# A change to a kernel

A Trainium2 kernel in raw Bass. Each change is traced through the code before it is run; then its result is given, and at the end why.

## The inputs

From the reference program:

~~~python
D_MODEL = 1024
BATCH = 1
SEQ = 256
DEPTH = 2
GRID_W = 64
CTX_LEN = 256
NORM_EPS = 1e-6
ROPE_BASE = 10000.0
Q_BLOCK = 128
MLA_HEADS = 6
MLA_Q_RANK = 256
MLA_KV_RANK = 128
MLA_NOPE = 64
MLA_ROPE = 32
MLA_V = 64
MLA_WIDTH = MLA_HEADS * MLA_V
MLA_SCALE = (MLA_NOPE + MLA_ROPE) ** -0.5
SWA_HEADS = 6
SWA_KV_HEADS = 2
SWA_REP = SWA_HEADS // SWA_KV_HEADS
SWA_HEAD_DIM = 64
SWA_WINDOW = 128
SWA_WIDTH = SWA_HEADS * SWA_HEAD_DIM
SWA_SCALE = SWA_HEAD_DIM ** -0.5
CONV_CH = 256
CONV_K = 3
MIX_WIDTH = MLA_WIDTH + SWA_WIDTH + CONV_CH
IN_SPLITS = (MLA_Q_RANK, MLA_KV_RANK, MLA_ROPE, SWA_WIDTH, SWA_KV_HEADS * SWA_HEAD_DIM, SWA_KV_HEADS * SWA_HEAD_DIM, CONV_CH, CONV_CH, CONV_CH)
IN_WIDTH = sum(IN_SPLITS)
N_EXPERTS = 16
EXPERT_FF = 512
EC_CAPACITY_FACTOR = 2
N_MOD = 6
HEAD_DIM = 64
N_HEADS = 4
MIX_WIDTH_2 = N_HEADS * HEAD_DIM
N_BRANCH = 4
MASK_VALUE = -1e30
SB_QBLOCK = 128
RWKV_DECAY_LORA = 64
RWKV_AAA_LORA = 64
RWKV_MV_LORA = 32
RWKV_GATE_LORA = 128
def setup_inputs(seed=0):
    out = dict(first_inputs(seed))
    for name, value in second_inputs(seed + 1).items():
        if name != "x":
            out[name + "_2"] = value
    return out
def setup_inputs(seed=0):
    import zlib
    import numpy as np
    out = dict(_drawn_inputs(seed))
    spreads = {}
    factors = {'norm1_g': 2.764,
     'mla_q_norm_g': 8.0,
     'mla_kv_norm_g': 8.0,
     'swa_sink': 64.0,
     'norm2_g': 3.036,
     'rwkv_k_k_2': 6.447,
     'rwkv_gn_w_2': 6.118,
     'rwkv_gn_b_2': 6.445,
     'rwkv_v0_2': 5.288,
     'hgrn_gn_g_2': 6.519,
     'norm2_g_2': 2.851,
     'final_g_2': 8.002}
    for name, (base, spread) in spreads.items():
        noise = np.random.default_rng([zlib.crc32(name.encode()), seed]).standard_normal(out[name].shape)
        drawn = base * np.exp(spread * noise) if base else spread * noise
        out[name] = jnp.asarray(drawn.astype(out[name].dtype))
    for name, factor in factors.items():
        out[name] = (out[name] * factor).astype(out[name].dtype)
    return out
~~~

## The kernel

This version passes the check below. Parts that the changes do not touch are left out, as marked.

~~~python
import numpy as np
import concourse.bass as bass
from concourse import mybir
from contextlib import ExitStack
F32 = mybir.dt.float32
U32 = mybir.dt.uint32
ALU = mybir.AluOpType
ACT = mybir.ActivationFunctionType
AX = mybir.AxisListType.X
P = 128
D = 1024
KD = D // P
S = 256
# ... lines 14 to 16 left out
L = 2
H1 = 6
NE, CAP, FF = 16, 32, 512
# ... lines 20 to 26 left out
def constants():
    cols, at, width = ([], []), {}, [0, 0]
    def put(name, a, first=False):
        a = np.asarray(a, np.float32)
        full = np.zeros((P, a.shape[1]), np.float32)
        full[:a.shape[0]] = a
        cols[first].append(full)
        at[name] = (first, width[first], a.shape[1])
        width[first] += a.shape[1]
# ... lines 36 to 49 left out
    put("seg", np.tile((i > 0)[None, :], (P, 4)))
# ... lines 51 to 70 left out
    put("cos_swa", np.tile(c, (4, 1)), True)
    put("sin_swa", np.tile(s, (4, 1)), True)
# ... lines 73 to 87 left out
    zero = np.concatenate([s, s, np.zeros((48, S))])
    put("cos_moba", np.concatenate([one, one]))
    put("sin_moba", np.concatenate([zero, zero]))
    put("rot_moba", rot(P, (0, 64), 8))
    e = np.zeros((32, 8, P), np.float32)
    for sg in range(8):
# ... lines 94 to 99 stand in the diff
CONST, CONST_AT, (N_BOTH, N_FIRST) = constants()
VECS = [
# ... lines 102 to 107 left out
class Book:
    def __init__(self):
# ... lines 110 to 127 stand in the diff
        return s, 1
# ... lines 129 to 135 stand in the diff
        kind, n = self.book.old.get(("join", self.engine, tag)) or ("chain", 0)
        return (self.sem(kind), n) if n else None
def program(nc, A, out, book, dbg=None, stop=None, RING=3):
    ctx = ExitStack()
    with ctx:
        def sb(name, n):
            return ctx.enter_context(nc.sbuf_tensor(name, [P, n], F32))
        def sem(name):
            return ctx.enter_context(nc.semaphore(name))
        tensor, scalar, vector = (Signals(n, nc, ctx, book) for n in ("tensor", "scalar", "vector"))
        loaded = [sem(f"slot_loaded_{i}") for i in range(RING)]
        const_loaded, small_loaded, stored = (sem(n) for n in ("const_loaded", "small_loaded", "stored"))
        V, SC, PE = nc.vector, nc.scalar, nc.tensor
# ... lines 149 to 153 left out
        mods = sb("mods", 2 * 96)[:, :].rearrange("p (l m s) -> p l m s", l=L, s=2)
        stat = sb("stat", 160)
# ... lines 156 to 161 left out
        AR1 = 16384
        n_first = N_FIRST + L * (2 * 576 + 768 + KD * NE + 12)
        AR = max(AR1 + n_first, 25096)
        arena = sb("arena", AR)
        o = AR1
        cst1 = arena[:, o:o + N_FIRST]
        o += N_FIRST
        uq = arena[:, o:o + L * 1152].rearrange("p (l k n) -> p l k n", l=L, k=2)
        o += L * 1152
        ukv = arena[:, o:o + L * 768].rearrange("p (l n) -> p l n", l=L)
        o += L * 768
# ... lines 173 to 178 stand in the diff
            return (cst1 if first else cst)[:, a:a + n]
        ident, ones = C("ident"), C("ones")
# ... lines 181 to 191 left out
        def mm(o, lhsT, rhs, k, n):
            return PE.matmul(o, lhsT, rhs, start=(k == 0), stop=(k == n - 1))
# ... lines 194 to 197 left out
        def take(pe, *key):
            if key[0] == "hgrn_scores":
                b = 6 + key[-1]
            else:
                b = turn[0] % rotating[0]
                turn[0] += 1
            if holder[b]:
                pe.wait_ge(*got(*holder[b]))
            holder[b] = key
            book.new[("bank",) + key] = b
            return banks[b]
        def bank(*key):
            return banks[book.old.get(("bank",) + key, 0)]
        def join(me, eng, tag):
            me.close(tag)
            for s in (tensor, scalar, vector):
                value = s.closed(tag)
                if value:
                    eng.wait_ge(*value)
        stream, used = [], {}
# ... lines 218 to 221 left out
        ADA_LATE = 12
# ... lines 223 to 256 left out
        def slot(n):
            src, k, w = stream[n]
            return ring[:, n % RING * SLOT:n % RING * SLOT + k * w].rearrange("p (k n) -> p k n", k=k)
        at = [0]
        def next_weights(pe):
            n = at[0]
            at[0] += 1
            pe.wait_ge(loaded[n % RING], 16 * (n // RING + 1))
            return slot(n)
        def chunk_read():
            book.new[("used", at[0] - 1)] = tensor.last
# ... lines 268 to 274 stand in the diff
                b = take(pe, "turned", s)
                PE.transpose(b[:, 0:n], stage[0:n, s, :], ident[0:n, 0:n]).then_inc(*tensor.mark("turned", s))
            b = take(pe, "sinks")
            mm(b[:, 0:12], ones[0:1, :], sink_row[:, 0:12], 0, 1).then_inc(*tensor.mark("sinks"))
            for s in range(2):
                for k in range(KD):
                    b = take(pe, "streams", s, k)
                    for j in range(2):
# ... lines 283 to 288 stand in the diff
                V.tensor_copy(dst, bank("turned", s)[:, 0:n]).then_inc(*vector.mark("turned", s))
            V.memset(sinkb, NEG).then_inc(*vector.mark("chain"))
            dve.wait_ge(*vector.now("chain"))
            dve.wait_ge(*tensor.at("sinks"))
            V.tensor_copy(sinkb[:, :, 6:12], bank("sinks")[:, 0:12].rearrange("p (l n) -> p l n", l=L))\
             .then_inc(*vector.mark("sinks"))
            for k in range(KD):
                dve.wait_ge(*tensor.at("streams", 0, k))
# ... lines 297 to 314 stand in the diff
                            vec[:, l * 48 + 4 * i:l * 48 + 4 * i + 4].unsqueeze(2).broadcast_to((P, 4, 2)), ALU.add)\
             .then_inc(*vector.mark("mods", l, i))
# ... lines 317 to 351 left out
        def project_tensor(pe, w, c0, n, T, key, parts=None):
# ... lines 353 to 356 left out
            last.then_inc(*tensor.mark(*key))
        def out_vector(dve, dst, src, *key):
            dve.wait_ge(*tensor.at(*key))
            V.tensor_copy(dst, src).then_inc(*vector.mark(*key))
        def out_scalar(act, dst, src, *key, func=ACT.Copy, **kw):
            act.wait_ge(*tensor.at(*key))
            SC.activation(dst, src, func, **kw).then_inc(*scalar.mark(*key))
        def rotate_tensor(pe, q, rot, K, key):
            b = take(pe, *key)
            mm(b[K, 0:S], rot, q, 0, 1).then_inc(*tensor.mark(*key))
# ... lines 367 to 372 left out
        def attend_tensor(pe, heads, prob, probT, tag, between=None):
            def scores(i):
                q, keys, nk = heads[i][0:3]
                for j in range(2):
                    b = take(pe, "scores", tag, i, j)
                    mm(b[:, 0:nk], q(j), keys, 0, 1).then_inc(*tensor.mark("scores", tag, i, j))
            def values(i):
                nk, vals, parts = heads[i][2:5]
                n = nk // P
                for j in range(2):
                    pe.wait_ge(*vector.at("probs", tag, i, j))
                    b = take(pe, "turned_probs", tag, i, j)
                    for k in range(n):
                        last = PE.transpose(b[:, k * P:(k + 1) * P], prob[i % 2][:, j, k * P:(k + 1) * P], ident)
                    last.then_inc(*tensor.mark("turned_probs", tag, i, j))
                b = take(pe, "attended", tag, i)
                for j in range(2):
                    pe.wait_ge(*got("turned_probs", tag, i, j))
                for k in range(n):
                    last = mm(b[parts, 0:S], vals(k), probT[i % 2][:, k, :], k, n)
                last.then_inc(*tensor.mark("attended", tag, i))
            for i in range(len(heads) + 1):
                if i < len(heads):
                    scores(i)
                if between:
                    between(i)
                if i:
                    values(i - 1)
        def attend_vector(dve, heads, prob, probT, tag, between=None):
            def stats(i):
                nk, mask, sink, scale = heads[i][2], heads[i][6], heads[i][7], heads[i][8]
                mx, nm, es = (stat[:, 32 + 8 * (i % 2) + 2 * n:34 + 8 * (i % 2) + 2 * n] for n in range(3))
# ... lines 405 to 437 left out
        def attend_scalar(act, heads, prob, probT, tag, between=None):
            def exps(i):
                nk, scale = heads[i][2], heads[i][8]
                nm, es, sm = (stat[:, 32 + 8 * (i % 2) + 2 * n:34 + 8 * (i % 2) + 2 * n] for n in (1, 2, 3))
                act.wait_ge(*vector.at("maxima", tag, i))
                if i >= 2:
                    act.wait_ge(*tensor.at("turned_probs", tag, i - 2, 1))
                for j in range(2):
                    SC.activation(prob[i % 2][:, j, 0:nk], bank("scores", tag, i, j)[:, 0:nk], ACT.Exp,
                                  bias=nm[:, j:j + 1], scale=scale, accum_out=sm[:, j:j + 1])\
                      .then_inc(*scalar.mark("scores", tag, i, j))
                SC.activation(es, es, ACT.Exp).then_inc(*scalar.mark("sink", tag, i))
            def outs(i):
                nk, parts, dst = heads[i][2], heads[i][4], heads[i][5]
                n = nk // P
                out_scalar(act, probT[i % 2][:, 0:n, 0:P],
                           bank("turned_probs", tag, i, 0)[:, 0:n * P].rearrange("p (k q) -> p k q", k=n),
                           "turned_probs", tag, i, 0)
                out_scalar(act, dst, bank("attended", tag, i)[parts, 0:S], "attended", tag, i)
            for i in range(len(heads) + 1):
                if i < len(heads):
                    exps(i)
                if between:
                    between(i)
                if i:
                    outs(i - 1)
        bcu, k96, cv = tiles(0, 6, 512), tiles(0, 6, 512), tiles(3072, 2, 512)
        swaq, kd, q96, vall = tiles(4096, 3, 512), tiles(5632, 2, 512), tiles(6656, 6, 512), tiles(9728, 4, 512)
        prob1 = [tiles(11776, 2, 512), tiles(12800, 2, 512)]
        probT1 = [tiles(13824, 4, 256), tiles(14848, 4, 256)]
# ... lines 468 to 481 left out
        def head_list(l, s):
            k0, nk = (0, T2) if s == 0 else (S, S)
            window = C("window").rearrange("p (a t) -> p a t", a=2)
            heads = []
            for hd in range(12):
                o = 64 * (hd % 2)
                parts = slice(o, o + 64)
                if hd < 6:
                    q = lambda j, hd=hd: q96[0:96, hd, s * S + j * P:s * S + j * P + P]
                    keys = k96[0:96, hd, k0:k0 + nk]
                    vals = lambda k, hd=hd: vall[:, k + 2 * s, 64 * hd:64 * hd + 64]
                else:
                    q = lambda j, hd=hd, parts=parts: swaq[parts, hd // 2 - 3, s * S + j * P:s * S + j * P + P]
                    keys = kd[parts, (hd - 6) // 3, k0:k0 + nk]
                    vals = lambda k, hd=hd: vall[:, k + 2 * s, 384 + 64 * ((hd - 6) // 3):448 + 64 * ((hd - 6) // 3)]
                heads.append((q, keys, nk, vals, parts, mix[parts, hd // 2, s * S:(s + 1) * S],
                              window if hd >= 6 and s == 0 else None, sinkb[:, l, hd:hd + 1],
                              MLA_SCALE if hd < 6 else HEAD_SCALE))
            return heads
        ROT_MLA = (C("rot_mla")[0:96, 0:96], C("cos_mla")[0:96, :], C("sin_mla")[0:96, :])
        def hybrid_tensor(pe, l):
# ... lines 503 to 514 left out
            last.then_inc(*tensor.mark("values", l))
            for g in range(2):
                b = take(pe, "keys", l, g)
                mm(b[:, :], C(f"dup{g}"), swak[:, 0, :], 0, 1).then_inc(*tensor.mark("keys", l, g))
                b = take(pe, "keys_rot", l, g)
                mm(b[:, 0:S], C(f"duprot{g}"), swak[:, 0, 0:S], 0, 1).then_inc(*tensor.mark("keys_rot", l, g))
# ... lines 521 to 529 left out
            pe.wait_ge(*vector.at("latent", l, "q"))
            for i in range(H1):
# ... lines 532 to 534 left out
                last.then_inc(*tensor.mark("q96", l, i))
            pe.wait_ge(*vector.at("latent", l, "kv"))
            for i in range(H1):
                b = take(pe, "k96", l, i)
                mm(b[LO, :], ukv[:, l, 128 * i:128 * i + 64], ckv[:, 0, :], 0, 1).then_inc(*tensor.mark("k96", l, i))
# ... lines 540 to 542 left out
                mm(b[:, 0:384], ckv[:, 0, j * P:(j + 1) * P], wv, 0, 1).then_inc(*tensor.mark("v_mla", l, j))
            for i in range(H1):
# ... lines 545 to 552 stand in the diff
                join(tensor, pe, ("ctx_done", l))
            for i in range(2):
                w = next_weights(pe)
# ... lines 556 to 562 left out
        def hybrid_vector(dve, l):
            TQ = T2 if l < L - 1 else S
            NS = TQ // S
# ... lines 566 to 591 left out
            for g in range(2):
                a, r = bank("keys", l, g), bank("keys_rot", l, g)
                dve.wait_ge(*tensor.at("keys", l, g))
                link(dve, V.tensor_tensor(kd[:, g, 0:S], a[:, 0:S], C("cos_swa"), ALU.mult))
                V.tensor_copy(kd[:, g, S:T2], a[:, S:T2]).then_inc(*vector.mark("keys", l, g))
# ... lines 597 to 602 left out
            for name, src, n, T, gname in (("q", cq, 2, TQ, "mla_q_norm_g"), ("kv", ckv, 1, T2, "mla_kv_norm_g")):
# ... lines 604 to 607 left out
                for i in range(n):
                    V.scalar_tensor_tensor(src[:, i, 0:T], src[:, i, 0:T], vc(gname, n * l + i), rstd[:, 0:T],
                                           ALU.mult, ALU.mult).then_inc(*vector.mark("latent", l, name))
                dve.wait_ge(*vector.now("latent"))
            for i in range(0, H1, 2):
                out_vector(dve, q96[0:96, i, 0:TQ], bank("q96", l, i)[0:96, 0:TQ], "q96", l, i)
            for i in range(0, H1, 2):
                out_vector(dve, k96[LO, i, :], bank("k96", l, i)[LO, :], "k96", l, i)
            for j in range(0, 4, 2):
                out_vector(dve, vall[:, j, 0:384], bank("v_mla", l, j)[:, 0:384], "v_mla", l, j)
            for i in range(H1):
                dve.wait_ge(*got("q96", l, i))
# ... lines 620 to 626 stand in the diff
                join(vector, dve, ("ctx_done", l))
            for d in range(KD):
                dve.wait_ge(*tensor.at("out", l, d))
                for s in range(NS):
                    xs = x[:, d, s * S:(s + 1) * S]
                    V.scalar_tensor_tensor(xs, bank("out", l, d)[:, s * S:(s + 1) * S], mods[:, l, 16 + d, s:s + 1], xs,
                                           ALU.mult, ALU.add).then_inc(*vector.mark("out", l, d))
            join(vector, dve, ("mixed", l))
        def hybrid_scalar(act, l):
# ... lines 636 to 650 left out
            for i in range(1, H1, 2):
                out_scalar(act, k96[LO, i, :], bank("k96", l, i)[LO, :], "k96", l, i)
            for j in range(1, 4, 2):
                out_scalar(act, vall[:, j, 0:384], bank("v_mla", l, j)[:, 0:384], "v_mla", l, j)
            act.wait_ge(*vector.at("rot", l, "kr"))
# ... lines 656 to 662 stand in the diff
                attend_scalar(act, head_list(l, 1), prob1, probT1, ("ctx", l))
                join(scalar, act, ("ctx_done", l))
            join(scalar, act, ("mixed", l))
        xg = arena[:, 0:8192].rearrange("p (k e c) -> p k e c", k=KD, e=NE)
        htok = arena[:, 8192:12288].rearrange("p (j d) -> p j d", j=4)
        sel = arena[:, 12288:14336].rearrange("p (s j e c) -> p s j e c", s=2, j=2, e=NE)
        aff = arena[:, 14336:14400].rearrange("p (j s e) -> p j s e", j=2, s=2)
        posT = arena[:, 14400:14464].rearrange("p (j s e) -> p j s e", j=2, s=2)
        affT, work, pos = (arena[0:32, 14464 + 256 * i:14720 + 256 * i] for i in range(3))
# ... lines 672 to 681 stand in the diff
            T, CS = NS * S, NS * CAP
            norm_tensor(pe, T, ("n2", l))
# ... lines 684 to 691 left out
            for j in range(2 * NS):
                for half in range(2):
# ... lines 694 to 696 left out
                    last.then_inc(*tensor.mark("htok", l, j, half))
            pe.wait_ge(*vector.at("aff", l))
# ... lines 699 to 701 left out
            last.then_inc(*tensor.mark("affT", l))
            pe.wait_ge(*vector.at("pos", l))
# ... lines 704 to 706 left out
            last.then_inc(*tensor.mark("posT", l))
            pe.wait_ge(*scalar.at("htok", l, 2 * NS - 1, 1))
            for s in range(NS):
                pe.wait_ge(*vector.at("sel", l, s, 1))
                for k in range(KD):
# ... lines 712 to 714 left out
                    last.then_inc(*tensor.mark("xg", l, s, k))
            for s in range(NS):
                for g in range(4):
                    sp = C("spread")[0:32, (4 * s + g) * P:(4 * s + g + 1) * P]
                    b = take(pe, "slot_of", l, s, g)
                    mm(b[:, 0:S], sp, pos, 0, 1).then_inc(*tensor.mark("slot_of", l, s, g))
                    b = take(pe, "weight_of", l, s, g)
                    mm(b[:, 0:S], sp, affT, 0, 1).then_inc(*tensor.mark("weight_of", l, s, g))
            join(tensor, pe, ("gathered", l))
            n0 = expert_chunk[l]
            assert at[0] == n0
# ... lines 726 to 749 stand in the diff
            for b in range(8):
                holder[b] = None
            for s in range(NS):
                for d in range(KD):
                    b = take(pe, "scattered", l, s, d)
                    for g in range(4):
                        last = mm(b[:, 0:S], yst[:, s, g, d * P:(d + 1) * P], scat[:, s, g, :], g, 4)
                    last.then_inc(*tensor.mark("scattered", l, s, d))
            join(tensor, pe, ("moe", l))
        def moe_vector(dve, l):
            NS = 2 if l < L - 1 else 1
            CS = NS * CAP
# ... lines 762 to 774 left out
            for s in range(NS):
# ... lines 776 to 779 left out
                V.tensor_tensor(a, a, mx[:, :, s:s + 1].broadcast_to((P, 2, NE)), ALU.mult).then_inc(*vector.mark("aff", l))
            dve.wait_ge(*tensor.at("affT", l))
            V.tensor_copy(affT, bank("affT", l)[0:32, 0:S]).then_inc(*vector.mark("chain"))
            V.tensor_copy(work, bank("affT", l)[0:32, 0:S]).then_inc(*vector.mark("affT", l))
            dve.wait_ge(*vector.now("affT"))
# ... lines 785 to 789 left out
            V.tensor_tensor(pos, pos, work, ALU.mult).then_inc(*vector.mark("pos", l))
            out_vector(dve, posT.rearrange("p j s e -> p (j s e)"), bank("posT", l)[:, 0:64], "posT", l)
            dve.wait_ge(*vector.now("posT"))
            for s in range(NS):
                for j in range(2):
                    V.tensor_tensor(sel[:, s, j], posT[:, j, s, :].unsqueeze(2).broadcast_to((P, NE, CAP)),
                                    C("slots").unsqueeze(1).broadcast_to((P, NE, CAP)), ALU.is_equal)\
                     .then_inc(*vector.mark("sel", l, s, j))
# ... lines 798 to 801 left out
            dve.wait_ge(*tensor.at("xg", l, NS - 1, KD - 1))
# ... lines 803 to 811 left out
            join(vector, dve, ("gathered", l))
# ... lines 813 to 827 stand in the diff
                    dve.wait_ge(*tensor.at("scattered", l, s, d))
                    xs = x[:, d, s * S:(s + 1) * S]
                    V.scalar_tensor_tensor(xs, bank("scattered", l, s, d)[:, 0:S], mods[:, l, 40 + d, s:s + 1], xs,
                                           ALU.mult, ALU.add).then_inc(*vector.mark("scattered", l, s, d))
            join(vector, dve, ("moe", l))
        def moe_scalar(act, l):
            NS = 2 if l < L - 1 else 1
            CS = NS * CAP
            norm_scalar(act, NS * S, ("n2", l))
            for s in range(NS):
                a = aff[:, :, s, :]
                act.wait_ge(vector.sem("router"), book.old.get(("vector", "shifted", l, s), 1))
# ... lines 840 to 843 left out
            for s in range(NS):
                for k in range(1, KD, 2):
                    out_scalar(act, xg[:, k, :, s * CAP:(s + 1) * CAP],
                               bank("xg", l, s, k)[:, :].rearrange("p (e c) -> p e c", e=NE), "xg", l, s, k)
            join(scalar, act, ("gathered", l))
            with act.Fori(0, NE // 4) as g:
# ... lines 850 to 864 stand in the diff
            a = arena[:, o:o + n]
            o += n
# ... lines 867 to 870 left out
        ys = [chan() for _ in range(4)]
# ... lines 872 to 882 left out
        NT, AkT, RbT, RkT, Tm, TT, Xm = (place(1024) for _ in range(7))
# ... lines 884 to 890 left out
        def turn_tensor(pe, src, *key):
# ... lines 892 to 895 left out
            last.then_inc(*tensor.mark(*key))
        def halves(b):
            return b[:, :].rearrange("p (j c) -> p j c", j=2)
        def head_sum_tensor(pe, src, *key):
            b = take(pe, *key)
            mm(b[:, :], C("heads"), src, 0, 1).then_inc(*tensor.mark(*key))
# ... lines 902 to 953 left out
        def moba_heads():
            causal = C("causal").rearrange("p (a t) -> p a t", a=2)
            heads = []
# ... lines 957 to 1043 left out
        def hgrn_vector(dve, l):
# ... lines 1045 to 1071 left out
            for lev in range(LEVELS + 1):
                n = 2 ** (lev + 1)
                half = n // 2
# ... lines 1075 to 1130 left out
        def rwkv_tensor(pe, l):
            W = rwkv_buffers()
# ... lines 1133 to 1140 left out
                last.then_inc(*tensor.mark("lora", l, dst))
# ... lines 1142 to 1145 left out
                last.then_inc(*tensor.mark("vmix1", l))
# ... lines 1147 to 1150 left out
                last.then_inc(*tensor.mark("vmix2", l))
# ... lines 1152 to 1196 left out
                    last.then_inc(*tensor.mark("dT", l, lev, par))
# ... lines 1198 to 1201 left out
                    last.then_inc(*tensor.mark("dTT", l, lev, par))
# ... lines 1203 to 1216 left out
                last.then_inc(*tensor.mark("W", l, j))
# ... lines 1218 to 1222 left out
                last.then_inc(*tensor.mark("SA", l, j))
# ... lines 1224 to 1247 left out
        def rwkv_vector(dve, l):
            W = rwkv_buffers()
            ld, av, gv, kk, Bc, rt, at_, bt, kt = (W[n] for n in ("ld", "av", "gv", "kk", "B", "rt", "at", "bt", "kt"))
# ... lines 1251 to 1293 left out
            V.tensor_tensor(ld, rt, ld, ALU.subtract).then_inc(*vector.mark("exponents", l))
            yield
            dve.wait_ge(*tensor.at("bonus", l))
            V.tensor_tensor(av, halves(bank("bonus", l)), v_, ALU.mult).then_inc(*vector.mark("bonus", l))
# ... lines 1298 to 1301 left out
            V.tensor_tensor(kt, kt, k_, ALU.mult).then_inc(*vector.mark("decayed", l))
# ... lines 1303 to 1306 left out
                V.tensor_scalar(kx[:, c, :], kt[:, c, 0:P], endx[:, c:c + 1], None, ALU.mult).then_inc(*vector.mark("moved", l))
# ... lines 1308 to 1332 left out
                    dve.wait_ge(*tensor.at("dTT", l, lev, par))
                    V.tensor_tensor(Tm[:, hs], Tm[:, hs], bank("dT", l, lev, par)[:, :], ALU.add).then_inc(*vector.mark("dT", l, lev, par))
                    V.tensor_tensor(TT[:, hs], TT[:, hs], bank("dTT", l, lev, par)[:, :], ALU.add).then_inc(*vector.mark("dTT", l, lev, par))
# ... lines 1336 to 1356 left out
        def rwkv_scalar(act, l):
            W = rwkv_buffers()
# ... lines 1359 to 1363 left out
                act.wait_ge(*tensor.at("lora", l, dst))
# ... lines 1365 to 1372 left out
                act.wait_ge(*tensor.at("vmix2", l))
# ... lines 1374 to 1410 left out
        Wm, SA = Xm[:, 0:512].rearrange("p (j c) -> p j c", j=2), Xm[:, 512:1024].rearrange("p (j c) -> p j c", j=2)
# ... lines 1412 to 1576 left out
        def ffn_scalar(act, l):
            norm_scalar(act, S, ("m2", l))
            for f in range(0, NF, 2):
                act.wait_ge(*tensor.at("ffn_gate", l, f))
                SC.activation(hid[:, f:f + 2, :], halves(bank("ffn_gate", l, f)), ACT.Silu).then_inc(*scalar.mark("ffn_gate", l, f))
# ... lines 1582 to 1614 left out
        late_loaded = sem("late_loaded")
        if dbg: dstored = sem("dstored")
# ... lines 1617 to 1623 left out
        def debug(me, eng, name):
            if dbg is not None and name in dbg:
                join(me, eng, ("debug", name))
                eng.wait_ge(dstored, 16 * (1 + list(dbg).index(name)))
        with nc.Block() as block:
            @block.tensor
            def _(pe):
                turn[0], at[0] = 0, 0
                pe.wait_ge(const_loaded, 16)
                pe.wait_ge(small_loaded, 16 * len(small_list))
# ... lines 1634 to 1639 stand in the diff
                for l in range(L):
                    hybrid_tensor(pe, l)
                    if l == 0: debug(tensor, pe, "xa")
                    moe_tensor(pe, l)
                    if l == 0: debug(tensor, pe, "x0")
# ... lines 1645 to 1653 left out
                for j in range(2):
                    for half in range(2):
                        pe.wait_ge(*vector.at("normed", "final2", 4 * half + 3))
# ... lines 1657 to 1659 left out
                        last.then_inc(*tensor.mark("tokens", j, half))
            @block.vector
            def _(dve):
# ... lines 1663 to 1684 left out
                    out_vector(dve, otok[:, j, 0:512], bank("tokens", j, 0)[:, :], "tokens", j, 0)
            @block.scalar
# ... lines 1687 to 1692 stand in the diff
                    if l == 0: debug(scalar, act, "xa")
                    moe_scalar(act, l)
                    if l == 0: debug(scalar, act, "x0")
# ... lines 1696 to 1703 left out
                for j in range(2):
                    out_scalar(act, otok[:, j, 512:1024], bank("tokens", j, 1)[:, :], "tokens", j, 1)
            @block.sync
            def _(sp):
# ... lines 1708 to 1714 stand in the diff
                if dbg:
                    for i, nm in enumerate(dbg):
                        for s in (tensor, scalar, vector):
                            val = s.closed(("debug", nm))
                            if val: pass
                n = RING
                ecs = {expert_chunk[l]: l for l in range(L)}
                while n < len(stream):
                    m = n - RING
                    if m in ecs:
                        l = ecs[m]
# ... lines 1726 to 1735 stand in the diff
                                    step(g, q, c)
                                    qq, cc = q + (c + RING) // 3, (c + RING) % 3
                                    src = sources[cc].rearrange("e (k p) n -> p e k n", p=P)[:, bass.ds(4 * g + qq, 1)]
                                    later = m + 3 * q + c + RING
                                    sp.dma_start(slot(later), src.rearrange("p e k n -> p (e k) n"))\
# ... lines 1741 to 1750 left out
                    n += 1
                sp.wait_ge(*vector.at("tokens", 1, 0))
                sp.wait_ge(*scalar.at("tokens", 1, 1))
                sp.dma_start(out[0].rearrange("(j p) d -> p j d", p=P), otok).then_inc(stored, 16)
# ... lines 1755 to 1760 stand in the diff
                        for s in (tensor, scalar, vector):
                            val = s.closed(("debug", nm))
                            if val: pool.wait_ge(*val)
                        pool.dma_start(dbg[nm], views[nm]).then_inc(dstored, 16)
                        pool.wait_ge(dstored, 16 * (1 + list(dbg).index(nm)))
_INS = ["x", "c", "ctx", "c_ctx", "ada_w", "ada_b", "norm1_g", "w_in", "mla_q_norm_g", "mla_w_uq", "mla_kv_norm_g",
        "mla_w_ukv", "swa_sink", "conv_w", "w_o", "norm2_g", "router_w", "exp_w_gate", "exp_w_up", "exp_w_down",
        "final_norm_g", "norm1_g_2", "w_in_2", "rwkv_mu_2", "rwkv_w0_2", "rwkv_w2_2", "rwkv_a0_2", "rwkv_a2_2",
        "rwkv_g2_2", "rwkv_k_k_2", "rwkv_k_a_2", "rwkv_r_k_2", "rwkv_gn_w_2", "rwkv_gn_b_2", "rwkv_v0_2",
        "rwkv_v1_2", "rwkv_v2_2", "hgrn_lb_logits_2", "hgrn_gn_g_2", "w_branch_2", "w_out_2", "norm2_g_2",
        "w_ffn_gate_2", "w_ffn_up_2", "w_ffn_down_2", "final_g_2"]
def kernel(**inputs):
# ... lines 1773 to 1776 left out
    book = Book()
    for _ in range(2):
# ... lines 1779 to 1786 left out
~~~

## The check

Each version is built for the chip and then run in the instruction-level simulator with its race detector on. The run must end, and the outputs must be finite and agree with the reference within bounds. A version can fail by a data race, a semaphore race, a deadlock, NaN or inf, wrong values, a read of memory that it has not written, or a refusal by the build. The simulator fills memory that was never written with NaN and refuses most reads of bytes that still belong to an earlier tile. The race detector takes semaphore waits and drains, with what follows from them, as order. Queue order serves between TensorE's matmuls and transposes, except in the row-tile case below; on another engine it does not order a compute instruction's write after an earlier compute instruction's read, whatever the distance. It also counts as data races, when nothing orders them, two engines on one PSUM bank and 32-partition quadrant, reads included; two matmuls from different row tiles of one tiling mode into one bank and quadrant; and two Pool instructions in which different Q7 cores both read or both write the same 16 partitions, the cores being counted from each operand's start partition. A wait on an engine's compute instruction covers its earlier compute instructions. Most reads of SBUF or PSUM bytes last written under another tensor's name are refused, padding included.

## Change 1, to the kernel above

~~~diff
--- before.py
+++ after.py
@@ -94,6 +94,7 @@
         for p in range(P):
             e[(sg // 4) * 16 + (sg % 4) * 4 + p // CAP, sg, p] = 1.0
     put("spread", e.reshape(32, -1), True)
+    put("pick", (i[:, None] % 32 == np.arange(2)[None, :]), True)
     put("slot", (i % CAP + 1)[:, None], True)
     put("slots", np.tile(np.arange(1, CAP + 1)[None, :], (P, 1)), True)
     return np.concatenate(cols[0] + cols[1], 1), at, width
@@ -110,18 +111,27 @@
         self.old, self.new = {}, {}
     def turn(self):
         self.old, self.new = self.new, {}
+FAMILY = {w: family for family, words in {
+    "routing": ("aff", "affT", "pos", "posT", "sel", "xg", "htok"), "scatter": ("slot", "weight", "scattered"),
+    "heads": ("q96", "k96", "v", "keys", "values", "latent"), "lora": ("vmix1", "vmix2"),
+    "solve": ("NT", "dT", "dTT", "level"), "state": ("W", "SA"),
+    "decays": ("bonus", "rk", "moved", "decayed", "exponents", "exponentials"), "turned": ("streams", "sinks", "cond"),
+}.items() for w in words}
+def family(kind):
+    word = kind.split("_")[0]
+    return FAMILY.get(word, word)
 class Signals:
     def __init__(self, engine, nc, ctx, book):
         self.engine, self.nc, self.ctx, self.book, self.sems, self.n = engine, nc, ctx, book, {}, {}
         self.last = None
     def sem(self, kind):
-        kind = kind.split("_")[0]
+        kind = family(kind)
         if kind not in self.sems:
             self.sems[kind] = self.ctx.enter_context(self.nc.semaphore(f"{self.engine}_{kind}"))
             self.n[kind] = 0
         return self.sems[kind]
     def mark(self, *key):
-        s, kind = self.sem(key[0]), key[0].split("_")[0]
+        s, kind = self.sem(key[0]), family(key[0])
         self.n[kind] += 1
         self.book.new[(self.engine,) + key] = self.n[kind]
         self.last = (kind, self.n[kind])
@@ -129,7 +139,7 @@
     def at(self, *key):
         return self.sem(key[0]), self.book.old.get((self.engine,) + key, 1)
     def now(self, kind):
-        return self.sem(kind), self.n[kind.split("_")[0]]
+        return self.sem(kind), self.n[family(kind)]
     def close(self, tag):
         self.book.new[("join", self.engine, tag)] = self.last
     def closed(self, tag):
@@ -173,6 +183,10 @@
         rtr = arena[:, o:o + L * 128].rearrange("p (l k e) -> p l k e", l=L, k=KD)
         o += L * 128
         sinkb = arena[:, o:o + L * 12].rearrange("p (l n) -> p l n", l=L)
+        o += L * 12
+        cond32 = arena[:, o:o + 32 * KD].rearrange("p (k n) -> p k n", k=KD)
+        cond_rows = arena[:, AR1 - 512:AR1]
+        assert o + 32 * KD <= AR
         banks = [ctx.enter_context(nc.psum_tensor(f"bank{i}", [P, 512], F32)) for i in range(8)]
         def C(name):
             first, a, n = CONST_AT[name]
@@ -268,7 +282,6 @@
         stage = arena[:, 0:384].rearrange("p (s c) -> p s c", c=P)
         xtok = arena[:, 512:512 + 4096].rearrange("p (s j d) -> p s j d", s=2, j=2)
         sink_row = stat[0:1, 128:152]
-        cond = stat[:, 80:96].rearrange("p (s k) -> p s k", s=2)
         TURNS = ((0, P), (1, rows - P), (2, 16))
         def start_tensor(pe):
             for s, n in TURNS:
@@ -283,6 +296,7 @@
                         last = PE.transpose(b[:, j * P:(j + 1) * P], xtok[:, s, j, k * P:(k + 1) * P], ident)
                     last.then_inc(*tensor.mark("streams", s, k))
         def start_vector(dve):
+            V.memset(cond32, 0.0).then_inc(*vector.mark("turned_cond"))
             for s, n in TURNS:
                 dve.wait_ge(*tensor.at("turned", s))
                 dst = vec[:, s * P:s * P + n] if s < 2 else stat[:, 64:80]
@@ -297,18 +311,29 @@
                 V.tensor_copy(x[:, k, 0:S], bank("streams", 0, k)[:, 0:S]).then_inc(*vector.mark("streams", 0, k))
         def start_scalar(act):
             act.wait_ge(*vector.at("turned", 2))
-            SC.activation(stat[:, 80:96], stat[:, 64:80], ACT.Silu).then_inc(*scalar.mark("cond"))
+            act.wait_ge(*vector.at("turned_cond"))
+            SC.activation(cond32[:, :, 0:2], stat[:, 64:80].rearrange("p (s k) -> p k s", s=2), ACT.Silu).then_inc(*scalar.mark("cond"))
             for k in range(KD):
                 act.wait_ge(*tensor.at("streams", 1, k))
                 SC.activation(x[:, k, S:T2], bank("streams", 1, k)[:, 0:S], ACT.Copy).then_inc(*scalar.mark("streams", 1, k))
+        def rows_tensor(pe, l, i):
+            w = next_weights(pe)
+            b = take(pe, "mods_rows", l, i)
+            for k in range(KD):
+                g = k % 4
+                last = mm(b[32 * g:32 * g + 32, :], cond32[:, k, :], w[:, k, :], k // 4, KD // 4)
+            last.then_inc(*tensor.mark("mods_rows", l, i))
+            chunk_read()
+        def rows_scalar(act, l, i):
+            if (l, i) != (0, 0):
+                act.wait_ge(*tensor.at("mods", *((l, i - 1) if i else (l - 1, 11))))
+            out_scalar(act, cond_rows, bank("mods_rows", l, i)[:, :], "mods_rows", l, i)
         def ada_tensor(pe, l, i):
-            w = next_weights(pe)
+            pe.wait_ge(*scalar.at("mods_rows", l, i))
             b = take(pe, "mods", l, i)
             for m in range(4):
-                for k in range(KD):
-                    last = mm(b[:, 2 * m:2 * m + 2], w[:, k, m * P:(m + 1) * P], cond[:, :, k], k, KD)
+                last = mm(b[:, 2 * m:2 * m + 2], cond_rows[:, m * P:(m + 1) * P], C("pick"), 0, 1)
             last.then_inc(*tensor.mark("mods", l, i))
-            chunk_read()
         def ada_vector(dve, l, i):
             dve.wait_ge(*tensor.at("mods", l, i))
             V.tensor_tensor(mods[:, l, 4 * i:4 * i + 4, :], bank("mods", l, i)[:, 0:8].rearrange("p (m s) -> p m s", s=2),
@@ -545,8 +570,12 @@
                 pe.wait_ge(*got("q96", l, i))
                 rotate_tensor(pe, q96[0:96, i, 0:S], ROT_MLA[0], slice(0, 96), ("rot", l, "q", i))
             join(tensor, pe, ("heads", l))
-            attend_tensor(pe, head_list(l, 0), prob1, probT1, ("lat", l),
-                          lambda i: ada_tensor(pe, 1, i) if l == 0 and i < ADA_LATE else None)
+            def ada(i):
+                if l == 0 and i:
+                    ada_tensor(pe, 1, i - 1)
+                if l == 0 and i < ADA_LATE:
+                    rows_tensor(pe, 1, i)
+            attend_tensor(pe, head_list(l, 0), prob1, probT1, ("lat", l), ada)
             join(tensor, pe, ("lat_done", l))
             if l < L - 1:
                 attend_tensor(pe, head_list(l, 1), prob1, probT1, ("ctx", l))
@@ -620,7 +649,7 @@
                 rotate_vector(dve, q96[0:96, i, 0:S], ROT_MLA[1], ROT_MLA[2], slice(0, 96), ("rot", l, "q", i))
             join(vector, dve, ("heads", l))
             attend_vector(dve, head_list(l, 0), prob1, probT1, ("lat", l),
-                          lambda i: ada_vector(dve, 1, i) if l == 0 and i < ADA_LATE else None)
+                          lambda i: ada_vector(dve, 1, i - 1) if l == 0 and i else None)
             join(vector, dve, ("lat_done", l))
             if l < L - 1:
                 attend_vector(dve, head_list(l, 1), prob1, probT1, ("ctx", l))
@@ -656,7 +685,8 @@
             for i in range(H1):
                 SC.activation(k96[HI, i, :], krb[HI, 0, :], ACT.Copy).then_inc(*scalar.mark("chain"))
             join(scalar, act, ("heads", l))
-            attend_scalar(act, head_list(l, 0), prob1, probT1, ("lat", l))
+            attend_scalar(act, head_list(l, 0), prob1, probT1, ("lat", l),
+                          lambda i: rows_scalar(act, 1, i) if l == 0 and i < ADA_LATE else None)
             SC.activation(mix[:, 6:8, 0:TQ], cv[:, :, 0:TQ], ACT.Copy).then_inc(*scalar.mark("chain"))
             join(scalar, act, ("lat_done", l))
             if l < L - 1:
@@ -672,10 +702,11 @@
         m8 = arena[0:32, 15232:15240]
         scat = h[:, 0:4, :].rearrange("p a b -> p (a b)").rearrange("p (s g t) -> p s g t", s=2, g=4)
         yst = arena[:, 8192:16384].rearrange("p (s g d) -> p s g d", s=2, g=4)
-        hid1 = h[:, 4:5, :].rearrange("p a b -> p (a b)").rearrange("p (i f c) -> p i f c", i=2, f=4)
-        GB, UB, YB = (0, 4), (1, 5), ((2, 3), (6, 7))
-        gate_made, up_made, half_made = sem("gate_made"), sem("up_made"), sem("half_made")
-        silu_done, hid_done = sem("silu_done"), sem("hid_done")
+        hid1, hidT = h[:, 4, :].rearrange("p (i f) -> p i f", i=2), h[:, 5, :].rearrange("p (i b n) -> p i b n", i=2, b=2)
+        xe = h[:, 6:8, :].rearrange("p i (k c) -> p i k c", k=KD)
+        GB, UB, YB, TB = (0, 4), (1, 5), (2, 6), (3, 7)
+        xe_ready, gate_made, up_made, down_made = sem("xe_ready"), sem("gate_made"), sem("up_made"), sem("down_made")
+        silu_done, hid_done, turned_made, turned_out = sem("silu_done"), sem("hid_done"), sem("turned_made"), sem("turned_out")
         half_out = sem("half_out_scalar"), sem("half_out_vector")
         def moe_tensor(pe, l):
             NS = 2 if l < L - 1 else 1
@@ -726,24 +757,30 @@
             with pe.Fori(0, NE // 4) as g:
                 for q in range(4):
                     e = NE * l + q
+                    pe.wait_ge(xe_ready, e + 1 + 4 * g)
+                    pe.wait_ge(hid_done, max(e - 1, 0) + 4 * g)
                     for c, (B, made) in enumerate(((GB, gate_made), (UB, up_made))):
                         n = n0 + 3 * q + c
                         pe.wait_ge(loaded[n % RING], 16 * (n // RING + 1) + (16 * 12 // RING) * g)
-                        if c == 0:
-                            pe.wait_ge(hid_done, max(e - 1, 0) + 4 * g)
-                        for f in range(4):
-                            for k in range(KD):
-                                last = mm(banks[B[q % 2]][:, 64 * f:64 * f + CS], slot(n)[:, k, f * P:(f + 1) * P],
-                                          xg[:, k, bass.ds(4 * g + q, 1), 0:CS].rearrange("p e c -> p (e c)"), k, KD)
+                        for k in range(KD):
+                            for hf_ in range(2):
+                                last = mm(banks[B[q % 2]][64 * hf_:64 * hf_ + 64, 0:256], xe[:, q % 2, k, :],
+                                          slot(n)[:, k, hf_ * 256:(hf_ + 1) * 256], k, KD)
                         last.then_inc(made, 1)
+                    pe.wait_ge(hid_done, e + 1 + 4 * g)
+                    for b in range(2):
+                        last = PE.transpose(banks[TB[q % 2]][:, b * P:(b + 1) * P], hid1[:, q % 2, b * P:(b + 1) * P], ident)
+                    last.then_inc(turned_made, 1)
                     n = n0 + 3 * q + 2
                     pe.wait_ge(loaded[n % RING], 16 * (n // RING + 1) + (16 * 12 // RING) * g)
-                    pe.wait_ge(hid_done, e + 1 + 4 * g)
+                    pe.wait_ge(turned_out, e + 1 + 4 * g)
                     for half in range(2):
                         pe.wait_ge(half_out[half], max(e - 1, 0) + 4 * g)
-                        for f in range(4):
-                            last = mm(banks[YB[q % 2][half]][0:CS, :], hid1[:, q % 2, f, 0:CS], slot(n)[:, f, half * 512:(half + 1) * 512], f, 4)
-                        last.then_inc(half_made, 1)
+                    for f in range(4):
+                        for half in range(2):
+                            last = mm(banks[YB[q % 2]][64 * half:64 * half + 64, :], hidT[:, q % 2, f % 2, 64 * (f // 2):64 * (f // 2) + 64],
+                                      slot(n)[:, f, half * 512:(half + 1) * 512], f, 4)
+                    last.then_inc(down_made, 1)
             at[0] += 3 * NE
             for i in range(2):
                 pe.wait_ge(half_out[i], NE * (l + 1))
@@ -813,15 +850,16 @@
             with dve.Fori(0, NE // 4) as g:
                 for q in range(4):
                     e = NE * l + q
-                    hd = hid1[:, q % 2, :, 0:CS]
-                    uv = banks[UB[q % 2]][:, 0:256].rearrange("p (f c) -> p f c", f=4)[:, :, 0:CS]
                     dve.wait_ge(silu_done, e + 1 + 4 * g)
                     dve.wait_ge(up_made, e + 1 + 4 * g)
-                    V.tensor_tensor(hd, hd, uv, ALU.mult).then_inc(hid_done, 1)
-                    dve.wait_ge(half_made, 2 * e + 2 + 8 * g)
+                    V.tensor_tensor(hid1[:, q % 2], hid1[:, q % 2], banks[UB[q % 2]][:, 0:256], ALU.mult).then_inc(hid_done, 1)
+                    dve.wait_ge(turned_made, e + 1 + 4 * g)
+                    dve.wait_ge(down_made, max(e - 1, 0) + 4 * g)
+                    V.tensor_copy(hidT[:, q % 2].rearrange("p b n -> p (b n)"), banks[TB[q % 2]][:, 0:256]).then_inc(turned_out, 1)
+                    dve.wait_ge(down_made, e + 1 + 4 * g)
                     for s in range(NS):
                         ins = V.tensor_copy(yst[32 * q:32 * q + 32, s, bass.ds(g, 1), 512:1024].rearrange("p g d -> p (g d)"),
-                                            banks[YB[q % 2][1]][s * CAP:(s + 1) * CAP, :])
+                                            banks[YB[q % 2]][64 + s * CAP:64 + (s + 1) * CAP, :])
                     ins.then_inc(half_out[1], 1)
             for s in range(NS):
                 for d in range(KD):
@@ -850,15 +888,29 @@
                 for q in range(4):
                     e = NE * l + q
                     act.wait_ge(gate_made, e + 1 + 4 * g)
-                    act.wait_ge(half_made, max(2 * e - 2, 0) + 8 * g)
-                    gv = banks[GB[q % 2]][:, 0:256].rearrange("p (f c) -> p f c", f=4)[:, :, 0:CS]
-                    SC.activation(hid1[:, q % 2, :, 0:CS], gv, ACT.Silu).then_inc(silu_done, 1)
-                    act.wait_ge(half_made, 2 * e + 1 + 8 * g)
+                    act.wait_ge(turned_made, max(e - 1, 0) + 4 * g)
+                    SC.activation(hid1[:, q % 2], banks[GB[q % 2]][:, 0:256], ACT.Silu).then_inc(silu_done, 1)
+                    act.wait_ge(down_made, e + 1 + 4 * g)
                     for s in range(NS):
                         ins = SC.activation(yst[32 * q:32 * q + 32, s, bass.ds(g, 1), 0:512].rearrange("p g d -> p (g d)"),
-                                            banks[YB[q % 2][0]][s * CAP:(s + 1) * CAP, :], ACT.Copy)
+                                            banks[YB[q % 2]][s * CAP:(s + 1) * CAP, :], ACT.Copy)
                     ins.then_inc(half_out[0], 1)
             join(scalar, act, ("moe", l))
+        def moe_pool(pool):
+            for l in range(L):
+                n = (2 if l < L - 1 else 1) * CAP
+                for s in (tensor, scalar, vector):
+                    value = s.closed(("gathered", l))
+                    if value:
+                        pool.wait_ge(*value)
+                if n < 2 * CAP:
+                    nc.gpsimd.memset(xe[:, :, :, n:2 * CAP], 0.0)
+                with pool.Fori(0, NE // 4) as g:
+                    for q in range(4):
+                        e = NE * l + q
+                        pool.wait_ge(up_made, max(e - 1, 0) + 4 * g)
+                        nc.gpsimd.tensor_copy(xe[:, q % 2, :, 0:n], xg[:, :, bass.ds(4 * g + q, 1), 0:n].rearrange("p k e c -> p k (e c)"))\
+                          .then_inc(xe_ready, 1)
         o = 0
         def place(n):
             nonlocal o
@@ -1634,6 +1686,7 @@
                 start_tensor(pe)
                 pe.wait_ge(*scalar.at("cond"))
                 for i in range(12):
+                    rows_tensor(pe, 0, i)
                     ada_tensor(pe, 0, i)
                 pe.wait_ge(late_loaded, 16 * (1 + len(late_list)))
                 join(tensor, pe, "start")
@@ -1687,6 +1740,8 @@
             def _(act):
                 loads_scalar(act)
                 start_scalar(act)
+                for i in range(12):
+                    rows_scalar(act, 0, i)
                 join(scalar, act, "start")
                 for l in range(L):
                     hybrid_scalar(act, l)
@@ -1708,7 +1763,7 @@
                 def load(n):
                     sp.dma_start(slot(n), stream[n][0]).then_inc(loaded[n % RING], 16)
                 def wait_used(n):
-                    kind, v = book.old.get(("used", n)) or ("mods", 1)
+                    kind, v = book.old.get(("used", n)) or ("mods_rows", 1)
                     sp.wait_ge(tensor.sem(kind), v)
                 for n in range(RING):
                     load(n)
@@ -1726,10 +1781,7 @@
                         sources = [A[w][l] for w in ("exp_w_gate", "exp_w_up", "exp_w_down")]
                         def step(g, q, c):
                             e = NE * l + q
-                            if c == 2:
-                                sp.wait_ge(half_made, 2 * e + 2 + 8 * g)
-                            else:
-                                sp.wait_ge((gate_made, up_made)[c], e + 1 + 4 * g)
+                            sp.wait_ge((gate_made, up_made, down_made)[c], e + 1 + 4 * g)
                         with sp.Fori(0, NE // 4 - 1) as g:
                             for q in range(4):
                                 for c in range(3):
@@ -1755,6 +1807,7 @@
                 sp.wait_ge(stored, 16)
             @block.gpsimd
             def _(pool):
+                moe_pool(pool)
                 if dbg:
                     views = {"xa": x, "x0": x, "y_sb": ys[0], "y_moba": ys[2], "y_hgrn": ys[3], "y_rwkv": ys[1]}
                     for nm in dbg:
~~~

### Trace

1. Hunks in order.
 - Constants: `pick`, 128x2, added to the first-program group; `N_FIRST` grows by 2.
 - `FAMILY`: several kinds on one engine share one semaphore.
 - Arena: `cond32` (256 columns after `sinkb`), `cond_rows` = columns 15872..16383.
 - Start: `cond` in `stat` removed; `cond32` zeroed by vector, filled by scalar.
 - ada: split into `rows_tensor`, `rows_scalar`, `ada_tensor`.
 - Attention callbacks: ada shifted by one, rows on tensor and scalar.
 - MoE: new views of `h`, banks GB (0,4), UB (1,5), YB (2,6), TB (3,7), new semaphores, Pool copies into `xe`.
 - Blocks: tensor and scalar start loops, `wait_used` default, `step` waits, `moe_pool`.

2. Can merged semaphores satisfy a wait early? `mark` stores `self.n[kind]` under the family, and `at`, `now` and `closed` return through the same family. Each `Signals` object is incremented by its own engine only, so count v still names one instruction. Family names map to themselves: `family("heads")` is "heads", `family("turned_cond")` is "turned". `vector.sem("router")` paired with the key "shifted" involves no word in the table; the line storing "shifted" is left out.

3. Space. The first-program sum is 16384 + `N_FIRST` + 4120, then 256 more, against at least 25096. The guard `assert o + 32 * KD <= AR` holds when `N_FIRST` is at most 4336. Most `put` lines are left out, so the total cannot be formed.

4. `cond32`: vector memsets all 256 columns and marks "turned_cond"; scalar waits for it before `SC.activation(cond32[:, :, 0:2], ...)`. Input `p (s k) -> p k s` is [P,8,2], as is the output. PE waits on `scalar.at("cond")`. All 32 columns per k are written, 30 of them zero.

5. `rows_tensor`: k=0..3 go to partitions 0, 32, 64, 96 with the start flag (`k // 4` is 0); k=4..7 accumulate onto the same quadrants. The Trainium skill's PSUM page says the start flag clears the bank only on the quadrants written, so the four interleaved groups do not disturb each other. K is 128 throughout, so these are column tiles, not row tiles. All [128,512] of the bank is written before scalar copies it.

6. `ada_tensor`: `cond_rows[:, m*P:(m+1)*P]` transposed times `pick` sums partitions with p%32 equal to 0 or 1: four partial rows per stream. The output is [128,2] in columns 2m..2m+1, which `ada_vector` reads as before. In `pick`, `i` is the length-128 vector that `slot` also uses.

7. Is `pick` loaded before PE reads it? It lies in `cst1`. PE waits `const_loaded` 16 and all of `small_loaded` first, while `late_loaded` is waited only after the twelve ada calls. Which semaphore carries `cst1` is in left-out lines (`loads_scalar`, 1617 to 1623). If it were the extra one in `16 * (1 + len(late_list))`, the read would be unordered. The printed lines do not settle this; it remains an open risk.

8. `cond_rows` reuse: scalar write i waits tensor "mods" i-1, the last read; PE waits scalar "mods_rows" i. For (1,0) the wait names (0,11). `probT1` ends at 15872, exactly where `cond_rows` begins; the other tiles of lines 468 to 481 are left out. `yst` overlaps it, but is written only after the gathered join.

9. Does the attention interleave deadlock? For i=0 PE does scores 0, rows 0. For i=5: scores 5, ada 4, rows 5, values 4. For i=12: ada 11, values 11. Scalar at 5: exps 5, rows 5 (needs ada 4, earlier on PE), outs 4. PE's ada 4 needs scalar rows 4, in scalar step 4 after exps 4, which need vector's maxima 4. Vector at 5 does stats 5, then ada 4. Each step from 1 to 11 uses seven banks, the first and last fewer; with eight rotating, a take waits on a consumer that needs only PE work already issued. No cycle appears. Weight chunks: `chunk_read` follows the rows mark, which is where the slot is last read.

10. MoE shapes. `xe[:, q%2, k, :]` is [128,64]; gate and up give [64,256] at partitions 0 and 64. `hid1` holds partition 64*half+token. Transpose b gives column 64*half+token for FF rows of block 2*half+b. Down reads `hidT[:, q % 2, f % 2, 64*(f//2):...]`, which is block f. Output half 0 lands on partitions 0..63, half 1 on 64..127, as the two readers expect. Both transposes use the full `ident`.

11. Layer 1 has 32 slots: Pool zeroes `xe[:, :, :, 32:64]` in both buffers. The memset has no increment, yet the later `xe_ready` of the same queue covers it under the check's rule. In layer 0 all 64 columns are copied. Pool touches SBUF only, and starts at partition 0 on both operands, so each core stays on its own 16 partitions.

12. MoE reuse, expert e.
 - `xe`: Pool waits `up_made` e-1, so expert e-2's readers are done.
 - GB, UB: PE waits `hid_done` e-1, which follows silu and the multiply of e-2.
 - `hid1`: scalar waits `turned_made` e-1.
 - TB: PE had waited `turned_out` e in the preceding expert.
 - `hidT`: vector waits `down_made` e-1.
 - YB: PE waits both `half_out` e-1.
 Counts: g=0,q=0 gives 0; q=1 gives 0; q=2 gives 1; g=1,q=0 gives max(-1,0)+4 = 4, stricter than needed, met because expert 3 never needs expert 4. The last, e=15, waits 14.

13. PSUM sharing: scalar reads YB quadrants 0 and 1 while vector reads 2 and 3. The PSUM page permits different quadrants of one bank at once. Other banks have one user at a time by the waits above.

14. Cycle in the loop? PE: gate, up, `hid_done`, transposes, `turned_out`, down. Vector: multiply, copy, then `down_made`. Scalar: silu, then `down_made`. SP reloads on gate_made, up_made and down_made, e+1 each, matching the single increments per expert. All advance.

15. Entry and exit: Pool waits all three gathered closes before touching `h` or reading `xg`; PE, vector and scalar join too. After the loop PE waits both `half_out` at NE*(l+1), so `yst` is complete and the banks are free. Pool's last accesses reach the moe join through `xe_ready` and PE.

16. No printed line yields a fault. The riskiest access is PE's first read of `pick` against the load of `cst1`, whose semaphore is not visible; the riskiest printed access, Pool overwriting `xe`, is closed by `pool.wait_ge(up_made, max(e - 1, 0) + 4 * g)`. The forecast is a pass, with a data race on `pick` as the main alternative.

Verdict before the run: it passes the check (chance of passing: 66 in 100).

### Result

The version failed with a data race.

~~~text
RaceCondition: Single-core race (core 0)
READ(arena) without proper synchronization with prior op WRITE(arena) that updates late_loaded to 16, but this READ only waited on late_loaded >= 0. The prior op is SDMA packets on HWDGE queue of Activation (qActDynamicHW) engines 0,1,2,3,4,5,6,7,8,9,10,11,12,13,14,15 (#27 on engine 0).
Prior Instruction I-9845 : ACT DMACopy out=[dt.float32@arena_set+16384:[[25096, 128], [1, 3331]]] in=[dt.float32@consts_set+4353:[[7684, 128], [1, 3331]]] queue=qActDynamicHW mode=Copy oob_is_err=True cce_op=AluOpType.bypass single_packet=False ant_dge_precooked=True  update:S[late_loaded]+=16
Current Instruction I-115 :  PE Matmult wait:S[scalar_turned]>=3 out=[dt.float32@bank5_set:[[512, 128], [1, 2]]] in=[dt.float32@arena_set+19680:[[25096, 128], [1, 2]], dt.float32@arena_set+15872:[[25096, 128], [1, 128]]] start_tensor_calc=True stop_tensor_calc=True tile_size=(128, 128) tile_position=(0, 0) 
~~~

## Trying a fix

Step 7 left this open. I-115 reads arena columns 19680 and 19681, `pick`, inside the `cst1` load from 16384, 3331 columns wide, that raises late_loaded; PE waited for none of it. The repair needs operands ready earlier: `ident` slices supply them without a new load or wait.

~~~diff
--- before.py
+++ after.py
@@ -95,5 +95,4 @@
             e[(sg // 4) * 16 + (sg % 4) * 4 + p // CAP, sg, p] = 1.0
     put("spread", e.reshape(32, -1), True)
-    put("pick", (i[:, None] % 32 == np.arange(2)[None, :]), True)
     put("slot", (i % CAP + 1)[:, None], True)
     put("slots", np.tile(np.arange(1, CAP + 1)[None, :], (P, 1)), True)
@@ -333,5 +332,6 @@
             b = take(pe, "mods", l, i)
             for m in range(4):
-                last = mm(b[:, 2 * m:2 * m + 2], cond_rows[:, m * P:(m + 1) * P], C("pick"), 0, 1)
+                for g in range(4):
+                    last = mm(b[:, 2 * m:2 * m + 2], cond_rows[:, m * P:(m + 1) * P], ident[:, 32 * g:32 * g + 2], g, 4)
             last.then_inc(*tensor.mark("mods", l, i))
         def ada_vector(dve, l, i):
~~~

Columns 32g and 32g+1 of `ident` select partitions 32g and 32g+1, so four accumulated matmuls give the sum that `pick` gave. `start_tensor` already reads `ident`, before any late load is awaited. Each group ends before the next start flag, so finished columns keep their data. `N_FIRST` shrinks by 2 and counts stay. The remaining risk is a fault behind this early one, in the left-out arena tiles or the expert loop. Chance of passing: 77 in 100.

The patched version passed the check.

The run confirms that, with `pick` gone, no race or wrong value remains in the simulator; the patched version was not run on a chip. The patch cures the fault. It adds no wait and keeps the loads' overlap; it gives up only the constant and issues four matmuls per `m` where one stood. Deleting the `put` line was not tested alone. Another place is its `True` flag: without it `pick` would go to `cst`. The try's sentence that the repair needs operands ready earlier is too strict: a wait for the `cst1` load before PE's first read of `pick` would also order the two, if nothing that the load depends on waits for that read. That was not run. The load that fills `ident` is in left-out lines, so its order before the new reads rests on the passing run and on the earlier reads in `start_tensor`.

## Why change 1 failed

The deciding rule is in the Trainium skill's DMA page: only the full semaphore increment shows that data has landed. Before the change the start loop multiplied weights by `cond`, which scalar had made in `stat`, and read no first-group constant. The line `pe.wait_ge(late_loaded, 16 * (1 + len(late_list)))` after the twelve ada calls was therefore early enough. The chip would have the same hazard: PE could multiply by stale bytes. Whether timing would expose it is not run.

The trace in hindsight. Step 7 asked the right question and then left it as "an open risk", and step 16 still forecast a pass.

The printed code leaned strongly one way. `pe.wait_ge(const_loaded, 16)` admits one DMA, and `return (cst1 if first else cst)` shows two separate destinations. `start_tensor` reads `ident` and `ones` right after the early waits, so that single load likely serves `cst`. The wait `16 * (1 + len(late_list))` has one load beyond its list, and it stands after the first use of `pick`. `cst1` is followed in the arena by `uq` and `ukv`, and the printed read of `ukv`, in `hybrid_tensor`, comes after that wait. Membership of `small_list` was an alternative that the step did not weigh.

Step 3 can now be summed for the failing version: 16384 + 3331 + 4120 + 256 = 24091, within the 25096 columns of a row of the arena. The trace named no second fault, and the patched version showed none.

To carry over. When a change adds a constant to a group that is loaded separately, find the first reader on each engine and check that it is ordered after the group's full completion, by its own wait or through another engine that waited. Where the group's semaphore is unseen, count the loads that each visible wait admits.
